# A change to a kernel

A Trainium2 kernel in raw Bass. Each change is traced through the code before it is run; then its result is given, and at the end why.

## The inputs

From the reference program:

~~~python
D_MODEL = 2048
BATCH = 1
SEQ = 256
DEPTH = 1
D_MIX = D_MODEL
HG_DK = 128
HG_DV = 128
HG_WIDTH = D_MIX // 2
HG_HEADS = HG_WIDTH // HG_DV
HG_QK = HG_HEADS * HG_DK
GDN_DK = 128
GDN_DV = 128
GDN_WIDTH = D_MIX - HG_WIDTH
GDN_HEADS = GDN_WIDTH // GDN_DV
GDN_QK = GDN_HEADS * GDN_DK
CONV_K = 4
CHUNK = 64
D_FF = 4 * D_MODEL
N_MOD = 6
EPS = 1e-6
HG_COLS = 2 * HG_QK + 2 * HG_WIDTH
GDN_CONV_CH = 2 * GDN_QK + GDN_WIDTH
GDN_COLS = GDN_CONV_CH + GDN_WIDTH + 2 * GDN_HEADS
IN_COLS = HG_COLS + GDN_COLS
HEAD_DIM = 64
Q_BLOCK = 128
RMS_EPS = 1e-6
MASK_VALUE = -1e30
ALIBI_MAX_EXP = 8.0
FOX_HEADS = 7
NSA_HEADS = 8
NSA_KV_GROUPS = 2
NSA_CMP_LEN = 32
NSA_CMP_STRIDE = 16
NSA_SEL_BLOCK = 64
NSA_TOP_N = 16
NSA_WINDOW = 512
NSA_FORCE_SCORE = 1e4
DIL_CONFIGS = ((128, 1), (512, 4), (2048, 16))
DIL_HEADS_PER_GROUP = 3
DIL_HEADS = DIL_HEADS_PER_GROUP * len(DIL_CONFIGS)
DIFF_HEADS = 4
DIFF_QK_DIM = 64
DIFF_V_DIM = 2 * DIFF_QK_DIM
NSA_KV = NSA_KV_GROUPS * HEAD_DIM
def setup_inputs(seed=0):
    out = dict(first_inputs(seed))
    for name, value in second_inputs(seed + 1).items():
        if name != "x":
            out[name + "_2"] = value
    return out
def setup_inputs(seed=0):
    import zlib
    import numpy as np
    out = dict(_drawn_inputs(seed))
    spreads = {}
    factors = {'post_mix_norm': 3.46,
     'pre_ffn_norm': 3.545,
     'post_ffn_norm': 3.823,
     'hg_norm': 4.441,
     'gdn_norm': 5.573,
     'ada_b_2': 2.953,
     'norm_mix_g_2': 8.0,
     'norm_ffn_g_2': 8.0,
     'fox_f_bias_2': 40.287,
     'nsa_cmp_pos_2': 7.829,
     'diff_lambda_2': 6.421,
     'diff_subln_g_2': 49.244,
     'final_norm_g_2': 21.22}
    for name, (base, spread) in spreads.items():
        noise = np.random.default_rng([zlib.crc32(name.encode()), seed]).standard_normal(out[name].shape)
        drawn = base * np.exp(spread * noise) if base else spread * noise
        out[name] = __import__('jax').numpy.asarray(drawn.astype(out[name].dtype))
    for name, factor in factors.items():
        out[name] = (out[name] * factor).astype(out[name].dtype)
    return out
~~~

## The kernel

This version passes the check below. Parts that the changes do not touch are left out, as marked.

~~~python
from contextlib import ExitStack
import numpy as np
import concourse.bass as bass
from concourse import mybir
ALU = mybir.AluOpType
ACT = mybir.ActivationFunctionType
AX = mybir.AxisListType
F32 = mybir.dt.float32
F32R = mybir.dt.float32r
I32 = mybir.dt.int32
P = 128
SEQ = 256
TT = SEQ // P
D = 2048
KT = D // P
NMOD = 6 * KT
EPS = 1e-6
RING = 2
HALVES = 2
TURN = 8
KG = 4
CW = 512
NT = CW // P
HH = 8
HP = P // 2
LEVELS = [64, 32, 16, 8, 4, 2, 1]
HQ, HF, HI, HG, GQ, GK, GV, GG = range(0, 64, 8)
# ... lines 28 to 32 left out
C_BADA = VEC_AT["b_ada"]
# ... lines 34 to 40 left out
    def __init__(self, sem):
        self.sem, self.n = sem, 0
    def mark(self, ins):
        self.n += 1
        ins.then_inc(self.sem, 1)
        return self.n
    def link(self, eng, ins):
        eng.wait_ge(self.sem, self.mark(ins))
# ... lines 49 to 54 left out
    def __init__(self, source, unit, turns, first):
        self.source, self.unit, self.turns, self.first = source, unit, turns, first
        self.by_rows = False
        self.groups = unit * turns
# ... lines 59 to 67 left out
    ring = core.rows_ring if stream.by_rows else core.ring
    slot, rows = q % RING, src.shape[1] // HALVES
    if isinstance(i, int):
        slot = (stream.first + stream.unit * i + q) % RING
    for half in range(HALVES):
# ... lines 73 to 76 left out
        at = slice(half * rows, (half + 1) * rows)
        sp.dma_start(ring[:, slot, at, 0:src.shape[2]], src[:, at, :]).then_inc(core.landed[slot][half], 16)
def prefetch(sp, core, stream):
    for g in range(RING):
        refill(sp, core, stream, g // stream.unit, g % stream.unit)
# ... lines 82 to 93 left out
def level_mask(nc, core, pool, mask, low, n):
    L = LEVELS[n]
# ... lines 96 to 98 left out
    half = 1 - low
# ... lines 100 to 106 left out
AK = 2
ASLOTS = 4
FIRST_ASLOTS = 10
IN_1_ASLOTS = 2
AGROUPS = KT // AK
ADA_BANK = 7
def ada_column(which, chunk):
    return NMOD * which + NT * chunk
def add_bias(nc, core, which, chunk, chunks, bank=ADA_BANK):
    at, n = NT * chunk, NT * chunks
    bias = (C_BADA, C_BADA2)[which] + at
    sums = ada_column(which, chunk)
    return nc.vector.tensor_tensor(core.mod[:, which, at:at + n], core.ps[:, bank, sums:sums + n],
                                   core.cols[:, bias:bias + n], ALU.add)
FOLD = 32
def fold_rows(nc, core, bank, column, rows):
    chunks = rows.shape[1]
    parts = rows.rearrange("p c (t g) -> p (c t) g", g=P // FOLD)
    for g in range(P // FOLD):
        ins = nc.tensor.matmul(core.ps[FOLD * g:FOLD * (g + 1), bank, column:column + NT * chunks], core.fold[:],
                               parts[:, :, g], start=True, stop=True, skip_group_check=True)
    return ins
class Ada:
    def __init__(self, ctx, nc, core, parts, turns, slots=ASLOTS, ring=None, acc=None, folded=True, rows=None):
        self.slots, self.landed, self.folded = slots, core.ada_landed[slots], folded
        self.nc, self.core, self.turns = nc, core, turns
# ... lines 133 to 136 left out
        self.landed0, self.chunks0 = core.ada_landed_n[slots], core.ada_chunks
# ... lines 138 to 140 left out
        self.ring = ring if ring is not None else sb(f"ada_weights_{self.chunks0}", [P, slots, AK, CW])
# ... lines 142 to 154 left out
        _, which, chunk0, stride = self.parts[c]
        at, first = next((at, first) for of, first, _, at in self.groups if of == which)
        return i * stride + (at + chunk0 - first)
    def load(self, queue, i, q):
        w, _, chunk0, stride = self.parts[q // AGROUPS]
        queue.dma_start(self.ring[:, q % self.slots], w[:, q % AGROUPS, :, bass.ds((i * stride + chunk0) * CW, CW)]
                       ).then_inc(self.landed[q % self.slots], 16)
    def load_when_free(self, queue, i, q):
        steps = KT * self.per_turn
        queue.wait_ge(self.core.ada_steps, i * steps + (KT * self.chunks0 + AK * (q - self.slots + 1)))
        self.load(queue, i, q)
    def first_loads(self, queue):
        for q in range(self.slots):
            self.load(queue, 0, q)
    def other_loads(self, queue):
        n = self.per_turn * AGROUPS
        for load in range(self.slots, self.turns * n):
            self.load_when_free(queue, load // n, load % n)
# ... lines 173 to 175 left out
    def step(self, dve, i, s):
        nc, core, n = self.nc, self.core, self.per_turn
# ... lines 178 to 203 left out
        if k == KT - 1:
            dve.wait_ge(core.ada_steps, i * (KT * n) + KT * (self.chunks0 + c + 1))
            added = nc.vector.tensor_tensor(self.acc[:, c % self.accs, 0, :], self.acc[:, c % self.accs, 0, :], self.acc[:, c % self.accs, 1, :], ALU.add)
# ... lines 207 to 216 left out
    def sum_part(self, pe, i, c, bank=ADA_BANK):
        nc, core = self.nc, self.core
        _, which, chunk0, stride = self.parts[c]
        pe.wait_ge(core.ada_sums_ready, i * self.per_turn + (self.chunks0 + c + 1))
        for j in range(NT):
            column = i * (NT * stride) + (ada_column(which, chunk0) + j)
            ins = nc.tensor.matmul(core.ps[:, bank, bass.ds(column, 1)], self.acc[:, c % self.accs, 0, j * P:(j + 1) * P],
                                   core.ones[:, 0:1], start=True, stop=True, skip_group_check=True)
        ins.then_inc(core.ada_sums_taken, 1)
# ... lines 226 to 228 left out
    def sum_rows(self, pe):
        nc, core, chunks = self.nc, self.core, self.turns * self.per_turn
        pe.wait_ge(core.ada_sums_ready, self.chunks0 + chunks)
        for which, first, n, at in self.groups:
            ins = fold_rows(nc, core, ADA_BANK, ada_column(which, first), self.rows[:, at:at + n, :])
        ins.then_inc(core.ada_sums_taken, chunks)
    def add_biases(self, dve):
        dve.wait_ge(self.core.ada_sums_taken, self.chunks0 + self.turns * self.per_turn + 1)
        if self.folded:
            for which, first, n, _ in self.groups:
                add_bias(self.nc, self.core, which, first, n)
            return
# ... lines 241 to 268 stand in the diff
        in1=core.cols[:, C_PREMIX + first:C_PREMIX + end], op0=ALU.add, op1=ALU.mult)
def normalize_input(nc, core, n):
    tiles = slice(4 * n, 4 * n + 4)
    nc.vector.tensor_tensor(core.hT[:, tiles, :], core.xT[:, tiles, :], bcast(core.rs[:], 4), ALU.mult
# ... lines 273 to 286 stand in the diff
    sq_ready, sums_ready, root_ready = core.norm_sems
    x_in, vec_in, c_in, small_in, ones_done, ident_done, vec_t, c_t, x_t, x_free, made = (
        ctx.enter_context(nc.semaphore(n)) for n in
# ... lines 290 to 292 left out
    def sync(sp):
        rows = lambda a, r: a.rearrange("l n -> (l n)").rearrange("(r p) -> r p", p=P)
# ... lines 295 to 318 stand in the diff
        pool.wait_ge(core.pool.sem, core.pool.n)
# ... lines 320 to 325 left out
        core.eps_made = core.pool.n
        core.pool.link(pool, nc.gpsimd.memset(core.fold[:], 0.0))
        for g in range(P // FOLD):
# ... lines 329 to 334 stand in the diff
        core.pool.link(pool, nc.gpsimd.memset(core.pick[:], 0.0))
# ... lines 336 to 338 left out
        core.masks_made = core.pool.n
    def scalar(act):
        def load(part, at, src):
            act.dma_start(vec_rows[at:at + src.shape[0], part, 0:src.shape[1]], src).then_inc(vec_in, 16)
        rows = lambda a: a.rearrange("l n -> (l n)").rearrange("(r p) -> r p", p=P)
# ... lines 344 to 376 left out
        act.wait_ge(sums_ready, 1)
# ... lines 378 to 386 stand in the diff
        nc.tensor.transpose(core.ps[:, 5, 0:2 * KT], c_rows, core.ident[0:32, 0:32]).then_inc(c_t, 1)
# ... lines 388 to 397 left out
        for n, (name, rows) in enumerate(VEC_PARTS):
            ins = nc.tensor.transpose(core.ps[:, 4, VEC_AT[name]:VEC_AT[name] + rows],
                                      vec_rows[0:rows, n, :], core.ident[0:rows, 0:rows])
# ... lines 401 to 464 stand in the diff
    def __init__(self, sems, name, n, roots):
        self.name = name
        self.y_squared, self.y_summed, self.y_scaled, self.x_added, self.x_squared, self.x_summed, self.root, \
            self.x_scaled, self.squares_added = sems
        self.ys, self.sums, self.adds, self.roots, self.tiles = KT * n, n, 8 * n, roots, KT * n
WARM_BANK = 6
def keep_warm(nc, core, pe, products):
    for _ in range(products):
        nc.tensor.matmul(core.ps[:, WARM_BANK, 0:P], core.ident[:], core.ones[:], start=True, stop=True)
def sum_tiles(nc, core, pe, bank, squares, tiles):
    for k in tiles:
        ins = nc.tensor.matmul(core.ps[:, bank, 0:SEQ], core.ones[:], squares(k), start=(k == 0), stop=(k == KT - 1),
                               skip_group_check=True)
    return ins
class Additions:
    def __init__(self, nc, core, link, squares, ready, points, sum_point):
        self.nc, self.core, self.link, self.squares, self.ready = nc, core, link, squares, ready
        self.points, self.sum_point = points, sum_point
        self.last = max(points)
        self.tiles = points[self.last][0]
# ... lines 485 to 490 left out
        for to, first, n in additions:
# ... lines 492 to 497 left out
class YSquares:
    y_stays = True
    def __init__(self, nc, core, link, squares, points, sum_point):
        self.nc, self.core, self.link = nc, core, link
        self.squares = lambda k: squares(k, 1)[:, 0, :]
        self.added = Additions(nc, core, link, squares, lambda tiles: (link.y_squared, link.ys + tiles), points,
                               sum_point)
        self.summed = self.added.tiles
# ... lines 506 to 533 left out
    def __init__(self, nc, core, link, at, square_points, sum_points, gained=None, points=None, sum_point=None):
        self.nc, self.core, self.link, self.at, self.gained = nc, core, link, at, gained
        self.square_points, self.sum_points = square_points, sum_points
        self.summed = sum(len(tiles) for tiles in sum_points.values())
        self.added = None
# ... lines 539 to 545 left out
        first = 2 * n
# ... lines 547 to 550 left out
        for n, half, evicted in self.square_points.get((i, q), ()):
# ... lines 552 to 579 left out
    def __init__(self, nc, core, link, gain, which, shift, scale, x_squares, y_squares=None, y=None, y_gain=None,
                 y_gate=None, last_y=None):
        self.nc, self.core, self.link, self.last_y = nc, core, link, last_y
        self.gain, self.which, self.shift, self.scale = gain, which, shift, scale
        self.x_squares, self.y_squares, self.y, self.y_gain, self.y_gate = x_squares, y_squares, y, y_gain, y_gate
    def allocate(self, ctx, x, x0):
        self.x, self.x0 = x, x0
# ... lines 587 to 591 left out
        link = self.link
# ... lines 593 to 614 left out
    def factors(self, dve):
        nc, core, v = self.nc, self.core, self.core.dve
        if self.y is not None:
            nc.vector.tensor_tensor(self.factor[:, 0, :], core.mod[:, 0, self.y_gate:self.y_gate + KT],
                                    core.cols[:, self.y_gain:self.y_gain + KT], ALU.mult)
        v.link(dve, nc.vector.scalar_tensor_tensor(
            out=self.factor[:, 1, :], in0=core.mod[:, self.which, self.scale:self.scale + KT], scalar=1.0,
            in1=core.cols[:, self.gain:self.gain + KT], op0=ALU.add, op1=ALU.mult))
# ... lines 623 to 628 left out
        nc, core, link, hT = self.nc, self.core, self.link, self.core.hT
# ... lines 630 to 665 left out
    def __init__(self, nc, core, c):
        self.nc, self.core, self.c = nc, core, c
    def begin(self, tile_done, main, rest, rests0, chunks):
        self.tile_done, self.main, self.rest = tile_done, main, rest
        self.rests0, self.chunks, self.free0 = rests0, chunks, self.core.claimed[self.c]
# ... lines 671 to 679 left out
    def __init__(self, nc, core, c, dst, squares):
        super().__init__(nc, core, c)
        self.dst, self.squares = dst, squares
    def on_act(self, act, i):
        first = i * (2 * NT) + NT * self.c
# ... lines 685 to 693 left out
    def __init__(self, nc, core, c, sums):
        super().__init__(nc, core, c)
        self.sums = sums
    def on_act(self, act, i):
        nc, core = self.nc, self.core
# ... lines 699 to 713 left out
    def __init__(self, nc, core, c, gate):
        super().__init__(nc, core, c)
        self.gate = gate
# ... lines 717 to 732 left out
    def __init__(self, nc, core, gate, gate_ready, gate_used):
        super().__init__(nc, core, 0)
        self.gate, self.gate_ready, self.gate_used = gate, gate_ready, gate_used
# ... lines 736 to 746 left out
    def __init__(self, nc, core, sums, gate, gate_ready, gate_used):
        super().__init__(nc, core, 1)
        self.sums, self.gate, self.gate_ready, self.gate_used = sums, gate, gate_ready, gate_used
# ... lines 750 to 762 left out
def phase_split_product(nc, core, name, following, last_step, evictions=None, ada=None, ada_turns=None, entry=None,
                        leaving=None, late=None):
    st = core.streams[name]
    tr0, f0 = core.tiles_ready_n, list(core.claimed)
    g0, x0 = core.split_groups, core.split_phases
    chunks = 2
# ... lines 769 to 774 left out
        c, group = halves_of(q)
# ... lines 776 to 781 left out
        ring = None if wide else core.hT[:].rearrange("p a b -> p (a b)").rearrange(
            "p (s k n) -> p s k n", s=ASLOTS, k=AK)
        ada = Ada(ctx, nc, core, ada, with_ada, ring=ring) if ada else None
# ... lines 785 to 788 left out
        block = ctx.enter_context(nc.Block())
# ... lines 790 to 829 left out
        def _(sp):
            load_rest(sp, core, st)
            if following:
                prefetch(sp, core, core.streams[following])
# ... lines 834 to 1082 left out
            def _(pool):
                if ring is not None:
                    pool.wait_ge(core.x_low, KT * (x0 + 1))
                ada.first_loads(pool)
                ada.other_loads(pool)
# ... lines 1088 to 1094 left out
class Banks:
    COUNT = 6
    def __init__(self, ctx, nc, uses):
        self.at, self.order = {}, []
# ... lines 1099 to 1103 left out
        self.filled = ctx.enter_context(nc.semaphore("bank_filled"))
# ... lines 1105 to 1108 left out
        before = self.at[name] - self.COUNT
# ... lines 1110 to 1114 left out
class Ring:
    def __init__(self, ctx, nc, name, banks):
        self.banks, self.order, self.at = banks, [], {}
        self.claimed, self.released = {"act": 0, "dve": 0}, {"act": 0, "dve": 0}
        self.filled = ctx.enter_context(nc.semaphore(f"{name}_filled"))
        self.emptied = {e: ctx.enter_context(nc.semaphore(f"{name}_emptied_{e}")) for e in self.claimed}
    def claim(self, pe, name, engine):
        before = len(self.order) - len(self.banks)
# ... lines 1123 to 1126 left out
        self.at[name] = len(self.order)
# ... lines 1128 to 1140 left out
class Pace:
    def __init__(self, programs):
        self.slot, self.programs = -1, programs
# ... lines 1144 to 1147 left out
        self.slot = slot
        for program in self.programs:
            next(program, None)
GDN_CHUNKS = (16, 17)
LEVEL_STEPS = (2, 1, 1, 1, 1)
STEPS_BEFORE_KEYS, STEPS_BEFORE_OUTPUTS = 5, 2
# ... lines 1154 to 1163 stand in the diff
    TILES = KG * st.unit
    SLOTS = TILES * st.turns
    LAST = st.turns - 1
    turn_of = {group * HH: turn for turn, group in enumerate(COLUMN_ORDER)}
    flat = lambda a, n: big[:, a:a + n, :].rearrange("p a b -> p (a b)")
    q_all, k_all = flat(HQ, HH), flat(HF, HH)
    NL = len(LEVELS) + 1
    f0, x0 = list(core.claimed), core.split_phases
    level_slot = lambda l: LEVEL_SLOT + LEVEL_SLOTS * l
    fill_slot = lambda l, n: level_slot(l) + 8 + 3 * n
    value_slot = level_slot(NL - 1) + 16
    head_slot = value_slot + 7
# ... lines 1176 to 1182 stand in the diff
        return k // 2, k % 2, 2 * (k % 2) + k // 2
    with ExitStack() as ctx:
        s = {n: ctx.enter_context(nc.semaphore(n)) for n in steps}
        for_heads = Ring(ctx, nc, "hgrn_bank", (4, 5, 6))
        ring = flat(GG, HH).rearrange("p (s k n) -> p s k n", s=IN_1_ASLOTS, k=AK)
        x = ctx.enter_context(nc.sbuf_tensor("in_1_h_parts", [P, KT, 2, SEQ], F32R))
        w = ctx.enter_context(nc.sbuf_tensor("in_1_weight_parts", [P, KG, 2, CW], F32R))
        X = ctx.enter_context(nc.sbuf_tensor("scaled", [P, 2, HH * SEQ], F32))
        A = ctx.enter_context(nc.sbuf_tensor("attn_t", [P, 3 * HH, P], F32))
# ... lines 1192 to 1200 stand in the diff
                       flat(GV, 2 * HH).rearrange("p (s k n) -> p s k n", s=ASLOTS, k=AK),
                       ctx.enter_context(nc.sbuf_tensor("turn_sums", [P, 1, 2, CW], F32)), rows=ada_rows[:, 0:2])
        ada = Ada(ctx, nc, core, [(w_ada, 0, 2 * NT + 2, 1)], LAST - 1, IN_1_ASLOTS, ring, pair_ada.acc,
                  rows=ada_rows[:, 2:])
        taps = big[:, HG:HG + 6, :].rearrange("p (a b) t -> p a b t", a=2)
        gate_work = A[0:HH, 0:4, :].rearrange("p b t -> p (b t)")
        both_gates = A[0:2 * HH, 6:8, :].rearrange("p b t -> p (b t)")
# ... lines 1208 to 1217 stand in the diff
            dve.wait_ge(core.x_high, KT * x0 + 4 * (n + 1))
# ... lines 1219 to 1225 stand in the diff
                eng.wait_ge(core.free[c], f0[c] + NT * (turn_of[columns] + 2))
        def acc(c, nt):
            return ps[:, 2 * c + nt // 2, (nt % 2) * SEQ:(nt % 2 + 1) * SEQ]
# ... lines 1229 to 1241 stand in the diff
                yield from pace.until(GATE_SLOT)
# ... lines 1243 to 1252 left out
                nc.tensor.matmul(ps[0:HH, bank, 0:SEQ], core.ident[0:2 * HH, HH:2 * HH], both_gates, start=True,
                                 stop=True, skip_group_check=True).then_inc(for_heads.filled, 1)
# ... lines 1255 to 1295 left out
            def outputs():
                for n in range(4):
# ... lines 1298 to 1302 left out
                    for j in range(2):
# ... lines 1304 to 1306 left out
                        nc.tensor.matmul(out[:, 0:P], v0, same[:, 2 * h, :], start=True, stop=True,
                                         skip_group_check=True)
                        nc.tensor.matmul(out[:, P:SEQ], v0, cross_of[:, h, :], start=True, stop=False,
                                         skip_group_check=True)
                        ins = nc.tensor.matmul(out[:, P:SEQ], v1, same[:, 2 * h + 1, :], start=False, stop=True,
                                               skip_group_check=True)
                    ins.then_inc(for_heads.filled, 1)
            def mean_squares():
                for n in range(4):
# ... lines 1316 to 1318 left out
                    nc.tensor.matmul(ps[:, bank, :], core.ones[:], X[:, 0, 512 * n:512 * n + 512], start=True,
                                     stop=True, skip_group_check=True).then_inc(for_heads.filled, 1)
            def key_squares():
                for n in range(8):
# ... lines 1323 to 1325 left out
                    nc.tensor.matmul(ps[:, bank, :], core.ones[:], rooted(n // 4)[:, 512 * (n % 4):512 * (n % 4) + 512],
                                     start=True, stop=True, skip_group_check=True).then_inc(for_heads.filled, 1)
# ... lines 1328 to 1330 left out
            for slot in range(SLOTS):
# ... lines 1332 to 1337 stand in the diff
                for nt in range(NT):
# ... lines 1339 to 1344 left out
                else:
                    pe.wait_ge(core.used, HALVES * (st.first + slot // KG) + k - 1)
                for nt in range(NT):
                    nc.tensor.matmul(acc(c, nt), w[:, k, 0, nt * P:(nt + 1) * P], x[:, kt, 1, :], start=False,
                                     stop=False, skip_group_check=True)
                    ins = nc.tensor.matmul(acc(c, nt), w[:, k, 1, nt * P:(nt + 1) * P], x[:, kt, 0, :], start=False,
                                           stop=(kt == KT - 1 and nt % 2 == 1), skip_group_check=True)
                    if kt == KT - 1 and nt == 1:
# ... lines 1353 to 1382 stand in the diff
                if i == turn_of[HG]:
                    act.wait_ge(s["added"], 3 * HH)
# ... lines 1385 to 1501 left out
            for slot in range(SLOTS):
                i, q, k = slot // TILES, slot % TILES // KG, slot % KG
                g, part = slot // KG, place(k)[2]
                if k < HALVES:
                    act.wait_ge(core.landed[g % RING][k], 16 * ((st.first + g) // RING + 1))
                if slot >= KG:
# ... lines 1508 to 1513 stand in the diff
                    empty(i - 1, slot % TILES // 2)
                pace.at(slot)
            act.wait_ge(core.ada_steps, KT * (ada.chunks0 + LAST - 1))
            for c in range(2):
                empty(LAST, c)
# ... lines 1519 to 1534 stand in the diff
            def forget():
# ... lines 1536 to 1566 left out
            def level(l):
                L = P if l == 0 else LEVELS[l - 1]
# ... lines 1569 to 1608 left out
            def gated():
# ... lines 1610 to 1632 left out
                for m in range(2):
                    yield from pace.until(mean_slot + 25 + m)
                    half = slice(m * 1024, (m + 1) * 1024)
# ... lines 1636 to 1658 left out
            for slot in range(SLOTS):
# ... lines 1660 to 1678 stand in the diff
                    if i > 1 and step_slot(n) == slot % TILES:
                        ada.step(dve, i - 2, n)
# ... lines 1681 to 1688 left out
def phase_gdn(nc, core, w_ada):
    big, ps = core.big, core.ps
    flat = lambda a, n: big[:, a:a + n, :].rearrange("p a b -> p (a b)")
# ... lines 1692 to 1698 left out
    for half in range(2):
# ... lines 1700 to 1709 left out
    with ExitStack() as ctx:
# ... lines 1711 to 1713 left out
        sem = lambda n: ctx.enter_context(nc.semaphore(n))
# ... lines 1715 to 1721 left out
        rows = ctx.enter_context(nc.sbuf_tensor("gdn_rows", [HH, 2, SEQ], F32))
# ... lines 1723 to 1736 left out
        ada = Ada(ctx, nc, core, [(w_ada, 0, chunk, 1) for chunk in GDN_CHUNKS], 1)
        block = ctx.enter_context(nc.Block())
# ... lines 1739 to 1771 left out
            def take_rows(first, end):
                for h in range(first, end):
                    banks.wait_filled(act, ("rows", h))
                    nc.scalar.activation(W[:, 3:5, h * SEQ:(h + 1) * SEQ],
                                         ps[:, banks.bank(("rows", h)), :].rearrange("p (a t) -> p a t", a=2), ACT.Copy
                                         ).then_inc(banks.emptied["act"], 1)
# ... lines 1778 to 1793 left out
                    ins = nc.scalar.activation(KTOK[:, 4 * n + j, :], quad_ps(("kt", n))[:, j, :], ACT.Copy,
                                               scale=pc[:, 5, 4 * n + j:4 * n + j + 1])
# ... lines 1796 to 2286 left out
        def _(sp):
            for g in range(RING, st.groups):
                refill(sp, core, st, g // TURN, g % TURN)
            prefetch(sp, core, core.streams["out_2"])
# ... lines 2291 to 2832 left out
    def __init__(self, nc, core, squared, summed, root, scaled, squares_at, roots_at):
        self.nc, self.core = nc, core
        self.squared, self.summed, self.rooted, self.scaled = squared, summed, root, scaled
        flat = lambda at: core.big[:, at:at + DIFF, :].rearrange("p a b -> p (a b)")
        self.squares, self.roots = flat(squares_at), flat(roots_at)
        self.heads = core.hT[:, KT - DIFF:KT, :].rearrange("p a b -> p (a b)")
# ... lines 2839 to 2871 left out
def build(nc, t, out):
    with ExitStack() as ctx:
# ... lines 2874 to 2900 left out
        core.rests_out, core.rests_n = sem("rests_out"), 0
        core.ada_chunks, core.ada_folded = 0, 0
        core.ada_folds = sem("ada_folds")
        core.norm_sems = [sem(n) for n in ("squares_ready", "sums_ready", "root_ready")]
        core.scaled, core.factored = sem("input_normalized"), sem("input_factored")
        core.ada_landed = {n: [sem(f"ada_landed_{n}_{s}") for s in range(n)] for n in (IN_1_ASLOTS, ASLOTS, FIRST_ASLOTS)}
        core.ada_landed_n = {IN_1_ASLOTS: 0, ASLOTS: 0, FIRST_ASLOTS: 0}
        core.ada_steps, core.ada_sums_ready, core.ada_sums_taken = (
            sem(f"ada_{n}") for n in ("steps", "sums_ready", "sums_taken"))
        core.streams, at = {}, 0
        w_ff2 = t["w_ff2"][0].rearrange("(g k p) n -> p g k n", p=P, k=KG)
# ... lines 2912 to 2921 stand in the diff
                ("ff_2", lambda i, q: w_ff2[:, q // 2, :, bass.ds((i * 2 + q % 2) * CW, CW)], 4 * TURN, 2),
                ("in_2", in_2_source(t["w_in_2"][0]), TURN, 7),
                ("out_2", by_columns(t["w_out_2"][0]), TURN, 2),
# ... lines 2925 to 2930 left out
        def into_squared(dst, squares):
            def step(eng, i, tile, acc):
                k = i * (2 * NT) + tile
                squares.square(k, acc)
                return nc.scalar.activation(dst[:, k, :], acc, ACT.Copy)
            return step
        def add_to_x(gate):
            def step(eng, i, tile, acc):
                k = i * (2 * NT) + tile
                x = core.xT[:, bass.ds(k, 1), :].rearrange("p a b -> p (a b)")
                return nc.vector.scalar_tensor_tensor(out=x, in0=acc, scalar=core.mod[:, 1, bass.ds(k + gate, 1)],
                                                      in1=x, op0=ALU.mult, op1=ALU.add)
# ... lines 2943 to 3012 left out
~~~

## The check

Each version is built for the chip and then run in the instruction-level simulator with its race detector on. The run must end, and the outputs must be finite and agree with the reference within bounds. A version can fail by a data race, a semaphore race, a deadlock, NaN or inf, wrong values, a read of memory that it has not written, or a refusal by the build. The simulator fills memory that was never written with NaN and refuses most reads of bytes that still belong to an earlier tile.

## Change 1, to the kernel above

~~~diff
--- before.py
+++ after.py
@@ -241,28 +241,60 @@
         for _, which, chunk0, stride in self.parts:
             for i in range(self.turns):
                 add_bias(self.nc, self.core, which, chunk0 + i * stride, 1)
-PE_CHUNKS, PE_BANK = (6, 7), 6
-DVE_CHUNKS = (0, 4, 1, 5, 2, 3)
-BEFORE_TURN = 5
-def ada_group(nc, core, pe, n):
-    stream = core.streams["ada_first"]
-    g = stream.first + n
-    kg, column = n % KG, NT * (n // KG)
-    for k in range(KG):
-        kt = KG * kg + k
-        if k % 2 == 0:
-            pe.wait_ge(core.landed[g % RING][k // 2], 16 * (g // RING + 1))
+QUARTERS = 4
+ROW_BANKS, COLUMN_BANKS = (5, 6), (7, 4)
+class InputModulation:
+    def __init__(self, ctx, nc, core, w, ring, rows):
+        self.nc, self.core, self.ring, self.rows = nc, core, ring, rows
+        self.w = w.rearrange("(g k p) n -> p g k n", p=P, k=AK)
+        self.landed = core.ada_landed[FIRST_ASLOTS]
+        self.used, self.rows_out, self.summed = (ctx.enter_context(nc.semaphore(n)) for n in (
+            "input_weights_used", "input_rows_out", "input_columns_summed"))
+    def chunk(self, m):
+        return m // 2 + QUARTERS * (m % 2)
+    def load(self, sp, first, end):
+        for n in range(first, end):
+            if n >= FIRST_ASLOTS:
+                sp.wait_ge(self.used, n - FIRST_ASLOTS + 1)
+            sp.dma_start(self.ring[:, n % FIRST_ASLOTS],
+                         self.w[:, n % AGROUPS, :, bass.ds(self.chunk(n // AGROUPS) * CW, CW)]
+                         ).then_inc(self.landed[n % FIRST_ASLOTS], 16)
+    def group(self, pe, quarter, r):
+        m = 2 * quarter + r // 4
+        if r % 4 == 0 and quarter:
+            pe.wait_ge(self.rows_out, m - 1)
+        for k in range(4 * (r % 4), 4 * (r % 4) + 4):
+            n = AGROUPS * m + k // AK
+            if k % AK == 0:
+                pe.wait_ge(self.landed[n % FIRST_ASLOTS], 16 * (n // FIRST_ASLOTS + 1))
+            at = slice(FOLD * (k % 4), FOLD * (k % 4) + FOLD)
+            ins = self.nc.tensor.matmul(self.core.ps[at, ROW_BANKS[m % 2], :],
+                                        self.core.c_act[:, k:k + 1].to_broadcast([P, FOLD]),
+                                        self.ring[:, n % FIRST_ASLOTS, k % AK, :], start=(k < 4), stop=(k >= KT - 4),
+                                        skip_group_check=True)
+        ins.then_inc(self.used, 2)
+    def take_rows(self, act, m):
+        act.wait_ge(self.used, AGROUPS * (m + 1))
+        if m >= self.rows.shape[1]:
+            act.wait_ge(self.summed, m - self.rows.shape[1] + 1)
+        self.nc.scalar.activation(self.rows[:, m % self.rows.shape[1], :], self.core.ps[:, ROW_BANKS[m % 2], :], ACT.Copy
+                                  ).then_inc(self.rows_out, 1)
+    def sum_columns(self, pe, m):
+        core = self.core
+        pe.wait_ge(self.rows_out, m + 1)
+        at = ada_column(0, self.chunk(m))
         for j in range(NT):
-            ins = nc.tensor.matmul(core.ps[:, PE_BANK, column + j:column + j + 1],
-                                   core.ring[:, g % RING, k, j * P:(j + 1) * P], core.c_act[:, kt:kt + 1],
-                                   start=(kt == 0 and j == 0), stop=(kt == KT - 1 and j == NT - 1),
-                                   skip_group_check=True)
-        if k % 2 == 1:
-            ins.then_inc(core.used, 1)
-def add_group_bias(nc, core, chunk):
-    at, sums = NT * chunk, NT * PE_CHUNKS.index(chunk)
-    return nc.vector.tensor_tensor(core.mod[:, 0, at:at + NT], core.ps[:, PE_BANK, sums:sums + NT],
-                                   core.cols[:, C_BADA + at:C_BADA + at + NT], ALU.add)
+            ins = self.nc.tensor.matmul(core.ps[:, COLUMN_BANKS[m // 2 % 2], at + j:at + j + 1],
+                                        self.rows[:, m % self.rows.shape[1], j * P:(j + 1) * P], core.fold[:, 0:1],
+                                        start=True, stop=True, skip_group_check=True)
+        ins.then_inc(self.summed, 1)
+    def factors(self, dve, quarter):
+        nc, core = self.nc, self.core
+        dve.wait_ge(self.summed, 2 * quarter + 2)
+        for m in (2 * quarter, 2 * quarter + 1):
+            core.dve.mark(add_bias(nc, core, 0, self.chunk(m), 1, COLUMN_BANKS[quarter % 2]))
+        dve.wait_ge(core.dve.sem, core.dve.n)
+        input_factors(nc, core, 4 * quarter, 4 * quarter + 4).then_inc(core.factored, 1)
 def input_factors(nc, core, first, end):
     return nc.vector.scalar_tensor_tensor(
         out=core.aff[:, 0, first:end], in0=core.mod[:, 0, KT + first:KT + end], scalar=1.0,
@@ -273,14 +305,13 @@
                             ).then_inc(core.scaled, 1)
 def shift_input(nc, core, act, n):
     act.wait_ge(core.scaled, n + 1)
-    act.wait_ge(core.factored, min(n, 2) + 1)
+    act.wait_ge(core.factored, n + 1)
     for k in range(4 * n, 4 * n + 4):
         ins = nc.scalar.activation(core.hT[:, k, :], core.hT[:, k, :], ACT.Identity, bias=core.mod[:, 0, k:k + 1],
                                    scale=core.aff[:, 0, k:k + 1])
     return ins
 SUMS_SETUP = 0
-def setup_programs(ctx, nc, core, t, ada, high_x, low_x):
-    pe_stream = core.streams["ada_first"]
+def setup_programs(ctx, nc, core, t, modulation, high_x, low_x):
     vec_rows = core.big[:, 16:19, :].rearrange("p a b -> p (a b)").rearrange("p (v n) -> p v n", n=P)
     c_rows = core.big[0:32, 20, 0:P]
     x_rows = core.big[:, 0:16, :].rearrange("p a b -> p (a b)").rearrange("p (t f) -> p t f", t=TT)
@@ -295,24 +326,12 @@
         sp.dma_start(c_rows[0:KT], rows(t["c"], KT)).then_inc(c_in, 16)
         sp.dma_start(c_rows[KT:2 * KT], rows(t["c_2"], KT)).then_inc(c_in, 16)
         sp.dma_start(x_rows, t["x"][0].rearrange("(t p) f -> p t f", p=P)).then_inc(x_in, 16)
-        for n in range(4):
-            ada.load(sp, 0, n)
-        prefetch(sp, core, pe_stream)
-        for n in range(4, FIRST_ASLOTS):
-            ada.load(sp, 0, n)
-        loads, groups = BEFORE_TURN * AGROUPS, pe_stream.groups
-        rest = loads - FIRST_ASLOTS - LAST_LOADS
-        for g in range(RING, groups):
-            refill(sp, core, pe_stream, g // pe_stream.unit, g % pe_stream.unit)
-            at = g - RING
-            for n in range(rest * at // (groups - RING), rest * (at + 1) // (groups - RING)):
-                ada.load_when_free(sp, 0, FIRST_ASLOTS + n)
-        for n in range(loads - LAST_LOADS, loads):
-            ada.load_when_free(sp, 0, n)
-        for g in range(RING):
-            refill(sp, core, core.streams["in_1"], 0, g)
-            for n in range(loads + AGROUPS // RING * g, loads + AGROUPS // RING * (g + 1)):
-                ada.load_when_free(sp, 0, n)
+        modulation.load(sp, 0, 2 * AGROUPS)
+        for quarter in range(1, QUARTERS):
+            for half in range(2):
+                g, m = 2 * quarter - 2 + half, 2 * quarter + half
+                refill(sp, core, core.streams["in_1"], g // TURN, g % TURN)
+                modulation.load(sp, AGROUPS * m, AGROUPS * (m + 1))
     def gpsimd(pool):
         nc.gpsimd.memset(core.ident[:], 0.0).then_inc(core.pool.sem, 1)
         core.pool.n += 1
@@ -329,6 +348,7 @@
             core.pool.link(pool, nc.gpsimd.affine_select(
                 out=core.fold[:], in_=core.fold[:], compare_op=ALU.not_equal, fill=1.0, base=-FOLD * g,
                 pattern=[[-1, FOLD]], channel_multiplier=1))
+        core.fold_made = core.pool.n
         for n in range(len(LEVELS)):
             level_mask(nc, core, pool, core.up_mask, 0, n)
         core.pool.link(pool, nc.gpsimd.memset(core.gates[:], 0.0))
@@ -378,9 +398,9 @@
         act.wait_ge(core.pool.sem, core.eps_made)
         nc.scalar.activation(core.rs[:], core.ps[:, SUMS_SETUP, 0:SEQ], ACT.Sqrt, bias=core.eps[:], scale=1.0 / D
                              ).then_inc(root_ready, 1)
-        core.act.link(act, shift_input(nc, core, act, 0))
+        modulation.take_rows(act, 0)
+        modulation.take_rows(act, 1)
         high_x(act, 0)
-        core.act.link(act, shift_input(nc, core, act, 1))
     def tensor(pe):
         pe.wait_ge(ident_done, 1)
         pe.wait_ge(c_in, 32)
@@ -401,64 +421,43 @@
         ins.then_inc(vec_t, 1)
         pe.wait_ge(core.act.sem, 1)
         pe.wait_ge(ones_done, 1)
-        for g in range(pe_stream.groups):
-            ada_group(nc, core, pe, g)
-            if g in SUM_BEHIND_GROUP:
-                c = SUM_BEHIND_GROUP.index(g)
-                ada.sum_part(pe, 0, c, SUM_BANKS[c])
-            if g == 1:
+        for r in range(8):
+            modulation.group(pe, 0, r)
+            if r == 1:
                 for k in range(KT):
                     if k % 4 == 0:
                         pe.wait_ge(sq_ready, k // 4 + 1)
                     ins = nc.tensor.matmul(core.ps[:, SUMS_SETUP, 0:SEQ], core.ones[:], core.big[:, k, :],
                                            start=(k == 0), stop=(k == KT - 1))
                 ins.then_inc(sums_ready, 1)
+            if r == 5:
+                pe.wait_ge(core.pool.sem, core.fold_made)
+                modulation.sum_columns(pe, 0)
     def vector(dve):
         v = core.dve
-        def steps(first, end):
-            for n in range(first, end):
-                ada.step(dve, 0, n)
-        def summed(chunks):
-            dve.wait_ge(core.ada_sums_taken, ada.chunks0 + chunks + 1)
         for f in (core.free[0], core.free[1]):
             dve.sem_inc(f, NT)
         dve.sem_inc(core.ada_sums_taken, 1)
         dve.wait_ge(core.act.sem, 1)
-        steps(0, KT)
         dve.wait_ge(vec_t, 1)
         v.link(dve, nc.vector.tensor_copy(core.cols[:], core.ps[:, 4, 0:N_VEC]))
         a, b = core.cols[:, C_LB:C_LB + HH], core.cols[:, C_LB + HH:C_LB + 2 * HH]
         v.link(dve, nc.vector.tensor_tensor(lb_tmp[:, 3, :], a, b, ALU.max))
         nc.vector.tensor_tensor(lb_tmp[:, 0, :], a, lb_tmp[:, 3, :], ALU.subtract).then_inc(made, 1)
         nc.vector.tensor_tensor(lb_tmp[:, 3, :], b, lb_tmp[:, 3, :], ALU.subtract).then_inc(made, 1)
-        steps(KT, 2 * KT)
         dve.wait_ge(core.act.sem, 4)
         v.link(dve, nc.vector.tensor_tensor(lb_tmp[:, 2, :], lb_tmp[:, 1, :], lb_tmp[:, 2, :], ALU.add))
         v.link(dve, nc.vector.reciprocal(lb_tmp[:, 2, :], lb_tmp[:, 2, :]))
         v.link(dve, nc.vector.tensor_tensor(core.lb[:, 0, :], lb_tmp[:, 1, :], lb_tmp[:, 2, :], ALU.mult))
         v.link(dve, nc.vector.tensor_scalar(core.lb[:, 1, :], core.lb[:, 0, :], -1.0, 1.0, ALU.mult, ALU.add))
         v.link(dve, nc.vector.tensor_scalar(core.gdn_cols[:, 3:4], core.gdn_cols[:, 2:3], -1.0, None, ALU.mult))
-        steps(2 * KT, 2 * KT + 8)
         dve.wait_ge(root_ready, 1)
         v.link(dve, nc.vector.reciprocal(core.rs[:], core.rs[:]))
         for n in range(4):
             normalize_input(nc, core, n)
-            steps(2 * KT + 8 + 2 * n, 2 * KT + 10 + 2 * n)
-        steps(3 * KT, 3 * KT + 8)
-        summed(2)
-        add_bias(nc, core, 0, 0, 1, SUM_BANKS[0])
-        v.link(dve, add_bias(nc, core, 0, NT, 1, SUM_BANKS[1]))
-        input_factors(nc, core, 0, 4).then_inc(core.factored, 1)
-        steps(3 * KT + 8, 4 * KT + 6)
+        modulation.factors(dve, 0)
         low_x(dve, 0)
-        summed(4)
-        add_bias(nc, core, 0, 1, 1, SUM_BANKS[2])
-        v.link(dve, add_bias(nc, core, 0, NT + 1, 1, SUM_BANKS[3]))
-        input_factors(nc, core, 4, 8).then_inc(core.factored, 1)
-        steps(4 * KT + 6, 5 * KT)
     return sync, gpsimd, scalar, tensor, vector
-LAST_LOADS = 2
-SUM_BEHIND_GROUP, SUM_BANKS = (2, 3, 5, 6), (7, 7, 5, 5, 4, 7)
 SUMS_X = 4
 SUMS_Y = 5
 class Link:
@@ -1154,10 +1153,14 @@
 AFTER_REFILL = {2: (2, 3), 3: (4,), 4: (5,), 5: (6, 7), 6: (8,), 7: (9,)}
 BEHIND_PAIR = {7: (8, 9)}
 PAIR_SLOT = 28
-X_HIGH_SLOTS = {2: (1,), 9: (2,), 22: (3,)}
-X_LOW_SLOTS = {4: (1,), 12: (2,), 23: (3,)}
-LEVEL_SLOT, LEVEL_SLOTS, TURN_STEP_SLOT, TAP_SLOTS = 78, 15, 3, 3
-ADA_SUM_SLOT, LAST_SUM_SLOT, TURN_SUM_SLOT, LAST_FACTORS_SLOT, GATE_SLOT = 28, 1, 18, 6, 28
+X_HIGH_SLOTS = {9: (1,), 17: (2,), 23: (3,)}
+X_LOW_SLOTS = {9: (1,), 17: (2,), 23: (3,)}
+GROUP_SLOTS = (0, 0, 0, 1, 2, 3, 4, 5)
+LAST_GROUP_SLOTS = (0, 0, 0, 1, 2, 2, 3, 4)
+FACTOR_SLOTS = {7: 1, 15: 2, 22: 3}
+ROW_SLOTS = {1: 2, 5: 3, 9: 4, 13: 5, 17: 6, 20: 7}
+LEVEL_SLOT, LEVEL_SLOTS, TAP_SLOTS = 78, 15, 3
+ADA_SUM_SLOT, GATE_SLOT = 28, 28
 def phase_in_1(nc, core, t, w_ada, w_in):
     st = core.streams["in_1"]
     big, ps, hT = core.big, core.ps, core.hT
@@ -1176,7 +1179,7 @@
     mean_slot = head_slot + 8
     steps = ("sig_ready", "f_ready", "lf_ready", "k_ready", "scanned", "diff_ready", "exp_ready", "prod_ready",
              "sq_ready", "rs_ready", "silu_ready", "convolved", "conv_act", "qk_squared", "qk_rooted", "z_ready", "softplus", "gates_in",
-             "last_shift", "tapped", "added")
+             "tapped", "added")
     qk_fill_slots = [head_slot + n for n in (-3, -2, -1, 1, 3, 5, 7, 9)]
     rooted = lambda part: flat((HQ, HF)[part], HH)
     def place(k):
@@ -1192,9 +1195,9 @@
         same, cross_of = A[:, 0:2 * HH, :], A[:, 2 * HH:3 * HH, :]
         EDGES = (slice(0, HP), slice(HP, P))
         TOP, LOW = EDGES
-        setup_ada = Ada(ctx, nc, core, [(w_ada, 0, chunk, 1) for chunk in DVE_CHUNKS], 1, FIRST_ASLOTS,
-                        flat(HG, 5 * HH).rearrange("p (s k n) -> p s k n", s=FIRST_ASLOTS, k=AK),
-                        A[:].rearrange("p b t -> p (b t)").rearrange("p (c z n) -> p c z n", c=3, z=2), folded=False)
+        modulation = InputModulation(
+            ctx, nc, core, w_ada, flat(HG, 5 * HH).rearrange("p (s k n) -> p s k n", s=FIRST_ASLOTS, k=AK),
+            A[:].rearrange("p b t -> p (b t)").rearrange("p (m n) -> p m n", n=CW))
         ada_rows = core.mod[:].rearrange("p w n -> p (w n)")[:, 2 * NMOD - (LAST + 1) * NT * P // FOLD:2 * NMOD].rearrange(
             "p (c b) -> p c b", c=LAST + 1)
         pair_ada = Ada(ctx, nc, core, [(w_ada, 0, 2 * NT + c, 1) for c in range(2)], 1, ASLOTS,
@@ -1208,10 +1211,7 @@
         b = hT[:, HH:2 * HH, :].rearrange("p a b -> p (a b)")
         def high_x(act, n):
             tiles = slice(4 * n, 4 * n + 4)
-            if n == KT // 4 - 1:
-                act.wait_ge(s["last_shift"], 1)
-            if n >= 2:
-                core.act.link(act, shift_input(nc, core, act, n))
+            core.act.link(act, shift_input(nc, core, act, n))
             nc.scalar.activation(x[:, tiles, 0, :], hT[:, tiles, :], ACT.Copy).then_inc(core.x_high, 4)
         def low_x(dve, n):
             tiles = slice(4 * n, 4 * n + 4)
@@ -1219,7 +1219,7 @@
             nc.vector.tensor_tensor(x[:, tiles, 1, :], hT[:, tiles, :], x[:, tiles, 0, :].bitcast(F32),
                                     ALU.subtract).then_inc(core.x_low, 4)
         setup_sync, setup_gpsimd, setup_scalar, setup_tensor, setup_vector = setup_programs(
-            ctx, nc, core, t, setup_ada, high_x, low_x)
+            ctx, nc, core, t, modulation, high_x, low_x)
         block = ctx.enter_context(nc.Block())
         def evicted(eng, columns):
             for c in range(2):
@@ -1229,13 +1229,30 @@
         @block.sync
         def _(sp):
             setup_sync(sp)
-            for g in range(RING, st.groups):
+            for g in range(2 * QUARTERS - 2, st.groups):
                 i, q = g // st.unit, g % st.unit
                 refill(sp, core, st, i, q)
                 for n in (BEHIND_PAIR if i == 1 else AFTER_REFILL).get(q, ()):
                     if 2 <= i + n // st.unit < st.turns:
                         ada.load_when_free(sp, i - 2 + n // st.unit, n % st.unit)
             prefetch(sp, core, core.streams["out_1"])
+        @block.gpsimd
+        def _(pool):
+            setup_gpsimd(pool)
+            pool.wait_ge(core.x_high, KT * (x0 + 1))
+            pair_ada.first_loads(pool)
+            pair_ada.other_loads(pool)
+            for part, first in ((0, 0), (1, 0), (2, HH)):
+                for j in range(HH):
+                    n = HH * part + j
+                    pool.wait_ge(s["tapped"], n + 1)
+                    to = hT[:, first + j, :]
+                    for tap in (2, 1, 0):
+                        back = 3 - tap
+                        core.pool.link(pool, nc.gpsimd.tensor_tensor(to[:, back:SEQ], to[:, back:SEQ],
+                                                                     taps[:, n % 2, tap, 0:SEQ - back], ALU.add))
+                    pool.sem_inc(s["added"], 1)
+                pool.sem_inc(s["convolved"], 1)
         @block.tensor
         def _(pe):
             def gates():
@@ -1332,6 +1349,18 @@
                 i, q, k = slot // TILES, slot % TILES // KG, slot % KG
                 c, row, part = place(k)
                 kt = 2 * q + row
+                if slot < (QUARTERS - 1) * 8:
+                    quarter, at = slot // 8 + 1, slot % 8
+                    last = quarter == QUARTERS - 1
+                    for r in range(8):
+                        if (LAST_GROUP_SLOTS if last else GROUP_SLOTS)[r] == at:
+                            modulation.group(pe, quarter, r)
+                            if r == 0:
+                                modulation.sum_columns(pe, 2 * quarter - 1)
+                    if at == 2:
+                        modulation.sum_columns(pe, 2 * quarter)
+                    if last and at == 6:
+                        modulation.sum_columns(pe, 2 * quarter + 1)
                 if i == 0 and c == 0 and kt % 4 == 0:
                     pe.wait_ge(core.x_low, KT * x0 + kt + 4)
                 pe.wait_ge(core.high_ready, slot + 1)
@@ -1353,30 +1382,9 @@
                         ins.then_inc(core.tile_ready, 1)
                 ins.then_inc(core.parts_used, 1)
                 pace.at(slot)
-                if slot == LAST_SUM_SLOT:
-                    setup_ada.sum_part(pe, 0, BEFORE_TURN - 1, SUM_BANKS[BEFORE_TURN - 1])
-                if slot == TURN_SUM_SLOT:
-                    setup_ada.sum_part(pe, 0, BEFORE_TURN, SUM_BANKS[BEFORE_TURN])
                 if i == LAST and slot % TILES == ADA_SUM_SLOT:
                     pair_ada.sum_rows(pe)
                     ada.sum_rows(pe)
-        @block.gpsimd
-        def _(pool):
-            setup_gpsimd(pool)
-            pool.wait_ge(core.x_high, KT * (x0 + 1))
-            pair_ada.first_loads(pool)
-            pair_ada.other_loads(pool)
-            for part, first in ((0, 0), (1, 0), (2, HH)):
-                for j in range(HH):
-                    n = HH * part + j
-                    pool.wait_ge(s["tapped"], n + 1)
-                    to = hT[:, first + j, :]
-                    for tap in (2, 1, 0):
-                        back = 3 - tap
-                        core.pool.link(pool, nc.gpsimd.tensor_tensor(to[:, back:SEQ], to[:, back:SEQ],
-                                                                     taps[:, n % 2, tap, 0:SEQ - back], ALU.add))
-                    pool.sem_inc(s["added"], 1)
-                pool.sem_inc(s["convolved"], 1)
         @block.scalar
         def _(act):
             def empty(i, c):
@@ -1508,6 +1516,8 @@
                     act.wait_ge(core.parts_used, slot - KG + 1)
                 nc.scalar.activation(w[:, k, 0, :], core.ring[:, g % RING, part, :], ACT.Copy
                                      ).then_inc(core.high_ready, 1)
+                if slot in ROW_SLOTS:
+                    modulation.take_rows(act, ROW_SLOTS[slot])
                 for n in X_HIGH_SLOTS.get(slot, ()):
                     high_x(act, n)
                 if i and slot % TILES in (0, 2):
@@ -1519,16 +1529,6 @@
         @block.vector
         def _(dve):
             v = core.dve
-            def last_factors():
-                dve.wait_ge(core.ada_sums_taken, BEFORE_TURN + 1)
-                v.mark(add_bias(nc, core, 0, 2, 1, SUM_BANKS[4]))
-                for chunk in PE_CHUNKS:
-                    v.mark(add_group_bias(nc, core, chunk))
-                dve.wait_ge(v.sem, v.n)
-                input_factors(nc, core, 8, KT).then_inc(core.factored, 1)
-            def last_shift():
-                dve.wait_ge(core.ada_sums_taken, len(DVE_CHUNKS) + 1)
-                add_bias(nc, core, 0, DVE_CHUNKS[BEFORE_TURN], 1, SUM_BANKS[BEFORE_TURN]).then_inc(s["last_shift"], 1)
             def halves(a, L):
                 parts = a.rearrange("p (n two l) -> p n two l", two=2, l=L)
                 return parts[:, :, 0, :], parts[:, :, 1, :]
@@ -1660,19 +1660,13 @@
                 i, k = slot // TILES, slot % KG
                 g, part = slot // KG, place(k)[2]
                 dve.wait_ge(core.high_ready, slot + 1)
-                if slot == HALVES:
-                    dve.wait_ge(core.used, HALVES * st.first)
                 ins = nc.vector.tensor_tensor(w[:, k, 1, :], core.ring[:, g % RING, part, :],
                                               w[:, k, 0, :].bitcast(F32), ALU.subtract)
                 ins.then_inc(core.used if k >= 2 else core.low_ready, 1)
                 for n in X_LOW_SLOTS.get(slot, ()):
                     low_x(dve, n)
-                if slot == LAST_FACTORS_SLOT:
-                    last_factors()
-                if TURN_STEP_SLOT <= slot < TURN_STEP_SLOT + KT:
-                    setup_ada.step(dve, 0, BEFORE_TURN * KT + slot - TURN_STEP_SLOT)
-                if slot == TURN_SUM_SLOT + 3:
-                    last_shift()
+                if slot in FACTOR_SLOTS:
+                    modulation.factors(dve, FACTOR_SLOTS[slot])
                 if 0 <= slot - PAIR_SLOT < 2 * KT:
                     pair_ada.step(dve, 0, slot - PAIR_SLOT)
                 for n in range(KT):
@@ -2912,10 +2906,7 @@
         w_down = t["ffn_w_down_2"][0].rearrange("(g k p) n -> p g k n", p=P, k=KG)
         gate, up = (t[n][0].rearrange("(g k p) n -> p g k n", p=P, k=KG) for n in ("ffn_w_gate_2", "ffn_w_up_2"))
         w_ada, w_ada_2 = t["w_ada"][0], t["ada_w_2"][0]
-        first = w_ada.rearrange("(g k p) n -> p g k n", p=P, k=KG)
         for name, source, unit, turns in (
-                ("ada_first", lambda i, q: first[:, q, :, PE_CHUNKS[i] * CW:(PE_CHUNKS[i] + 1) * CW], KG,
-                 len(PE_CHUNKS)),
                 ("in_1", by_rows(t["w_in"][0]), TURN, 8),
                 ("out_1", by_columns(t["w_out"][0]), TURN, 2),
                 ("ff_1", by_columns(t["w_ff1"][0]), TURN, 8),
~~~

### Trace

1. The diff, hunk by hunk.
 - `InputModulation` replaces `ada_group` and `add_group_bias`. It uses PSUM banks 5, 6 (rows) and 7, 4 (columns), semaphores `used`, `rows_out`, `summed`, and `ada_landed[10]`.
 - `shift_input` waits `factored` at `n + 1`.
 - `setup_programs`: sync issues modulation loads between `in_1` refills 0 to 5; gpsimd records `core.fold_made`; scalar takes rows 0, 1; tensor runs quarter 0; vector runs `factors(dve, 0)`.
 - The slot tables change: `X_HIGH_SLOTS`, `X_LOW_SLOTS`, `GROUP_SLOTS`, `LAST_GROUP_SLOTS`, `FACTOR_SLOTS`, `ROW_SLOTS`.
 - `phase_in_1`: `last_shift` goes; rows live in `A`; `high_x` always shifts; the gpsimd block moves up; the PE, ACT and DVE slot loops call the modulation.
 - The stream `ada_first` goes, so `in_1` is the first stream.

2. Shapes of the class. The weight ring is 10 x 2 x 512 = 10240 floats, and `flat(HG, 5 * HH)` is 40 x 256 = 10240, tiles 24 to 63, clear of setup tiles 0 to 20. `A` gives 24 x 128 / 512 = 6 rows. `chunk(m)` gives 0, 4, 1, 5, 2, 6, 3, 7, so each quarter has its shift and scale chunk. These agree.

3. Accumulation in `group`. `at` is 32 partitions by `k % 4`, with `start=(k < 4)` and `stop=(k >= KT - 4)`. Does one start wipe another quadrant's sum? The Trainium skill (PSUM) has the start flag clear the bank only on the quadrants written, so each of the four sums is its own. `sum_columns` then multiplies by `core.fold[:, 0:1]`, which is 1 at partitions 0, 32, 64 and 96: the right total. Its starts clear bits, not data, and nothing accumulates there later in the group.

4. Is `core.fold` written before PE reads it? `pe.wait_ge(core.pool.sem, core.fold_made)` stands before `sum_columns(pe, 0)`. The attribute exists while the tensor block is traced because the gpsimd block now precedes it. Closed.

5. Bank 4 holds the vector transposes until DVE copies them to `core.cols`. The first column write there is `sum_columns(2)` at PE slot 2, after PE slot 0 has waited for `x_low` of 4, which DVE raises after that linked copy. Closed. `for_heads` also uses banks 4 to 6; its gates start from `GATE_SLOT = 28`, beyond the DVE's slot 22 read.

6. Loads and `used`. Each group adds 2, so group number G leaves `used` at 2(G + 1). Load n needs n - 9. Loads 10 to 23 need at most 14, met by quarter 0 (16). Loads 24 to 31 need at most 22, met by quarter 1 r = 0 to 2 at PE slot 0, whose own loads 16 to 21 are already out. Loads 32 to 39 need at most 30, met by r = 6 at slot 4. No cycle through SP so far.

7. Setup chain. ACT `take_rows(0)` and `(1)` need `used` 8 and 16, given by quarter 0. DVE `factors(0)` needs `summed` 2: one at r = 5, the other from `sum_columns(1)` at PE slot 0, placed ahead of `pe.wait_ge(core.x_low, ...)`. `factored` reaches 1, ACT does `high_x(0)`, DVE `low_x(0)`, and PE passes slot 0. Closed.

8. Quarter 1, slots 0 to 7. ACT slot 1 does `take_rows(2)`, needing `used` 24 = 12 groups; quarter 1 r = 3 is at PE slot 1, before that slot's products. PE slot 0 has everything it needs, so this passes. ACT slot 5 does `take_rows(3)`, needing 32, and r = 7 is at PE slot 5, which needs nothing later from ACT. DVE slot 7 does `factors(1)`, needing `summed` 4: m = 2 at PE slot 2 and m = 3 at PE slot 8 behind group (2, 0). That group precedes slot 8's waits, so it passes and `factored` becomes 2.

9. PE slot 8. `i, q, k` = 0, 2, 0, and `place(0)` gives c = 0, row 0, so kt = 4. The groups with `GROUP_SLOTS[r] == 0` run: r = 0, 1, 2 of quarter 2. `used` is then 2 x 19 = 38. Next comes `if i == 0 and c == 0 and kt % 4 == 0: pe.wait_ge(core.x_low, KT * x0 + kt + 4)`, that is 8 above the base. Only `low_x(0)` has run, so the count is 4. Who raises it to 8?

10. `X_LOW_SLOTS` holds `9: (1,)`: DVE `low_x(1)` at slot 9, behind its wait on `x_high` of 4 * (1 + 1) = 8. That comes from ACT `high_x(1)`, at `X_HIGH_SLOTS` slot 9. Can ACT and DVE run ahead to slot 9 with PE at slot 8? ACT slot 9 waits `parts_used` 9 - 4 + 1 = 6, met since PE finished slot 7. So the reach alone is possible.

11. ACT's order inside slot 9: after the copy that raises `high_ready`, `if slot in ROW_SLOTS: modulation.take_rows(act, ROW_SLOTS[slot])`, then the `X_HIGH_SLOTS` loop. `ROW_SLOTS[9]` is 4, so `act.wait_ge(self.used, AGROUPS * (m + 1))` is a wait for 8 x 5 = 40. `used` is 38. The missing 2 come from group (quarter 2, r = 3), and `GROUP_SLOTS[3]` is 1, so PE issues it at slot 9.

12. Does anything else raise `used`, or let PE issue r = 3 earlier? `self.used` is incremented only in `group`. The PE stream is one program, and slot 9's group stands after slot 8's `x_low` wait. Nothing else raises `x_low` by then, since `low_x(1)` is called only at DVE slot 9. The cycle is closed: PE slot 8 waits for `x_low` 8; DVE slot 9 waits for `x_high` 8; ACT slot 9 waits for `used` 40; PE slot 9 would give it. The old tables had `high_x(1)` at ACT slot 2 and `low_x(1)` at DVE slot 4, with no row take in front.

13. Remaining places. Slot 16 repeats the form: kt = 8 wants `x_low` 12, from slot 17, where `take_rows(6)` wants `used` 56 and `LAST_GROUP_SLOTS[3]` puts its group at PE slot 17. `take_rows(6)` and `(7)` wait `summed` 1 and 2 before reusing rows 0 and 1; sound. The Ada counters drop `setup_ada` on both sides (chunks and steps), which is consistent in the printed lines; the constructor's hidden lines are not needed.

14. Weighing. No race or unwritten read was found ahead of slot 8 in the printed lines, and operands look legal. The slot 8 and 9 cycle does not depend on timing: three waits whose counts are fixed by tables. The forecast is that PE, ACT and DVE stop for ever near slot 8 of the first turn.

Verdict before the run: it deadlocks (chance of passing: 4 in 100).

### Result

The version deadlocked.

~~~text
DeadlockException: Deadlock detected!
simulate(): machine quiescent with 6 timeline(s) still parked — deadlock:
  Core 0: PE waits for DVE, DVE waits for ACT, ACT waits for PE.
  The program has branches, so an instruction said to be still to come may never run.
  Core 0: PE is stuck at I-1161 (EventSemaphore, just before kernel.py:1370): x_low_ready (Sem113) is 4 and must be >= 8. DVE I-6310 (TensorTensor, kernel.py:1219) would add 4, but comes 1 instruction after I-6309, where DVE is stuck; 58 more instructions would add to it.
  Core 0: DVE is stuck at I-6309 (EventSemaphore, just before kernel.py:1219): x_high_ready (Sem112) is 4 and must be >= 8. ACT I-5248 (Activation, kernel.py:1215) would add 4, but comes 7 instructions after I-5240, where ACT is stuck; 58 more instructions would add to it.
  Core 0: ACT is stuck at I-5240 (Activation, kernel.py:280): input_weights_used (Sem166) is 38 and must be >= 40. PE I-1180 (Matmult, kernel.py:271) would add 2, but comes 16 instructions after I-1161, where PE is stuck; 12 more instructions would add to it.
  Core 0: PL is stuck at I-611 (DMACopy, kernel.py:160): x_high_ready (Sem112) is 4 and must be >= 16. ACT I-5248 (Activation, kernel.py:1215) would add 4, but comes 7 instructions after I-5240, where ACT is stuck; 58 more instructions would add to it.
  Core 0: SP is stuck at I-154 (DMACopy, kernel.py:78): weights_used (Sem100) is 4 and must be >= 5. DVE I-6312 (TensorTensor, kernel.py:1663) would add 1, but comes 2 instructions after I-6309, where DVE is stuck; 627 more instructions would add to it.
~~~

## Trying a fix

Steps 9 to 12 found it: PE holds at x_low_ready 4 of 8, DVE at x_high_ready 4 of 8, ACT at input_weights_used 38 of 40. Tile group 1 must be split at slot 8, ahead of row take 4; step 13's twin needs slot 16.

~~~diff
--- before.py
+++ after.py
@@ -1154,6 +1154,6 @@
 BEHIND_PAIR = {7: (8, 9)}
 PAIR_SLOT = 28
-X_HIGH_SLOTS = {9: (1,), 17: (2,), 23: (3,)}
-X_LOW_SLOTS = {9: (1,), 17: (2,), 23: (3,)}
+X_HIGH_SLOTS = {8: (1,), 16: (2,), 23: (3,)}
+X_LOW_SLOTS = {8: (1,), 16: (2,), 23: (3,)}
 GROUP_SLOTS = (0, 0, 0, 1, 2, 3, 4, 5)
 LAST_GROUP_SLOTS = (0, 0, 0, 1, 2, 2, 3, 4)
~~~

`high_x(1)` at ACT slot 8 needs `factored` 2 from DVE slot 7, whose sums PE issues at the head of slot 8, before its `x_low` wait. Slot 16 repeats this with DVE slot 15. Slot 23 already serves PE slot 24. The later loads, row takes and sums trace through without a cycle. The risk is a race or a wrong value that the deadlock hid; the counts make a pass likely. Chance of passing: 88 in 100.

The patched version passed the check.

The passing run confirms that splitting tile groups 1 and 2 one slot earlier cures the fault and ends the run; it was not run on a chip. The order of the modulation is kept. "must be split at slot 8" and "needs slot 16" are too strong: by hand trace, `high_x` ahead of `take_rows` in slots 9 and 17 would also do. "whose sums PE issues at the head of slot 8" fits `sum_columns(3)`; `sum_columns(2)` is at slot 2.

## Why change 1 failed

Each engine meets its waits in program order, so a count that stands behind a blocked wait in the supplying engine does not come until that wait is met. Here the waits of PE, DVE and ACT need one another, so none is ever met. That follows from the code. Before the change ACT had no `take_rows` in its slots to hold up `high_x`. A chip would be expected to hang as well: the debugging page of the Trainium skill lists unsatisfiable semaphore waits as a cause of hangs.

The trace in hindsight. Steps 9 to 12 decided it, and the message confirms them. Step 13's second cycle, at PE slot 16 and ACT slot 17, recounts correctly but was never reached, so no run showed it; the patched version lacks it, having `high_x(2)` and `low_x(2)` at slot 16. The passing run also agrees with steps 3 to 7, in the simulator only. Step 13's remark on the Ada counters leans on constructor lines left out.

To carry over. When slot tables move waits among engines that feed one another, tabulate for each wait the slot that supplies its count, and also every wait that stands before that supply in the supplying engine, those placed earlier in the same slot included.
